# A change to a kernel

A Trainium2 kernel in raw Bass for eight cores. Each change is traced through the code before it is run; then its result is given, and at the end why.

## The inputs

From the reference program:

~~~python
D_MODEL = 1024
BATCH = 16
SEQ = 2048
DEPTH = 1
CHUNK = 64
Q_BLOCK = 128
NORM_EPS = 1e-6
NEG_INF = -1e30
DIFF_HEAD_DIM = 64
DIFF_HEADS = D_MODEL // (2 * DIFF_HEAD_DIM)
DIFF_V_DIM = 2 * DIFF_HEAD_DIM
DIFF_ROT_DIM = DIFF_HEAD_DIM // 4
ROPE_THETA = 500000.0
MLA_HEADS = 8
MLA_NOPE_DIM = 64
MLA_ROPE_DIM = 32
MLA_V_DIM = 64
MLA_Q_LORA = 3 * D_MODEL // 8
MLA_KV_LORA = D_MODEL // 4
MLA_ROPE_THETA = 10000.0
FFN_HIDDEN = ((8 * D_MODEL + 3 * 256 - 1) // (3 * 256)) * 256
PLE_DIM = 256
IN_SPLITS = (
    2 * DIFF_HEADS * DIFF_HEAD_DIM,
    2 * DIFF_HEADS * DIFF_HEAD_DIM,
    DIFF_HEADS * DIFF_V_DIM,
    MLA_Q_LORA,
    MLA_KV_LORA,
    MLA_ROPE_DIM,
    D_MODEL,
    D_MODEL,
)
IN_COLS = sum(IN_SPLITS)
IN_SPLIT_POINTS = [int(c) for c in np.cumsum(IN_SPLITS)[:-1]]
def setup_inputs(seed: int = 0) -> dict:
    key = jax.random.key(seed)
    ks = jax.random.split(key, 32)
    f32 = jnp.float32
    def nrm(k, shape, scale):
        return jax.random.normal(k, shape, f32) * scale
    def gain(k, shape):
        return 1.0 + 0.05 * jax.random.normal(k, shape, f32)
    L, D = DEPTH, D_MODEL
    return {
        "x": nrm(ks[0], (BATCH, SEQ, D), 1.0),
        "p": nrm(ks[1], (DEPTH, BATCH, SEQ, PLE_DIM), 1.0),
        "attn_norm": gain(ks[2], (L, D)),
        "w_in": nrm(ks[3], (L, D, IN_COLS), D ** -0.5),
        "b_gate": nrm(ks[4], (L, 2, D), 0.1),
        "lam_q1": nrm(ks[5], (L, DIFF_HEAD_DIM), 0.1),
        "lam_k1": nrm(ks[6], (L, DIFF_HEAD_DIM), 0.1),
        "lam_q2": nrm(ks[7], (L, DIFF_HEAD_DIM), 0.1),
        "lam_k2": nrm(ks[8], (L, DIFF_HEAD_DIM), 0.1),
        "diff_subln": gain(ks[9], (L, DIFF_V_DIM)),
        "w_o_diff": nrm(ks[10], (L, DIFF_HEADS * DIFF_V_DIM, D), (DIFF_HEADS * DIFF_V_DIM) ** -0.5),
        "q_norm": gain(ks[11], (L, MLA_Q_LORA)),
        "w_uq": nrm(ks[12], (L, MLA_Q_LORA, MLA_HEADS * (MLA_NOPE_DIM + MLA_ROPE_DIM)), MLA_Q_LORA ** -0.5),
        "kv_norm": gain(ks[13], (L, MLA_KV_LORA)),
        "w_ukv": nrm(ks[14], (L, MLA_KV_LORA, MLA_HEADS * (MLA_NOPE_DIM + MLA_V_DIM)), MLA_KV_LORA ** -0.5),
        "w_o_mla": nrm(ks[15], (L, MLA_HEADS * MLA_V_DIM, D), (MLA_HEADS * MLA_V_DIM) ** -0.5),
        "w_out": nrm(ks[16], (L, D, D), D ** -0.5),
        "ffn_norm": gain(ks[17], (L, D)),
        "w_ffn_gate": nrm(ks[18], (L, D, FFN_HIDDEN), D ** -0.5),
        "w_ffn_up": nrm(ks[19], (L, D, FFN_HIDDEN), D ** -0.5),
        "w_ffn_down": nrm(ks[20], (L, FFN_HIDDEN, D), FFN_HIDDEN ** -0.5),
        "ple_norm": gain(ks[21], (L, D)),
        "w_ple_gate": nrm(ks[22], (L, D, D), D ** -0.5),
        "b_ple_gate": nrm(ks[23], (L, D), 0.1),
        "w_ple": nrm(ks[24], (L, PLE_DIM, D), PLE_DIM ** -0.5),
        "final_norm": gain(ks[25], (D,)),
    }
~~~

## The kernel

This version passes the check below. Parts that the changes do not touch are left out, as marked.

~~~python
import math
from contextlib import ExitStack
import numpy as np
import ml_dtypes
import concourse.bass as bass
import concourse.mybir as mybir
from concourse.bass_utils import run_bass_kernel_spmd
F32 = mybir.dt.float32
BF16 = mybir.dt.bfloat16
AF = mybir.ActivationFunctionType
ALU = mybir.AluOpType
AX = mybir.AxisListType
NCORES = 8
SEQ_PER_CORE = 2
SQ = 2048
D = 1024
NT = 16
# ... lines 18 to 28 left out
SPANS = [(i,) for i in range(8)] + [(0, 1), (2, 3), (4, 5, 6)]
# ... lines 30 to 32 left out
class Banks:
    def __init__(self):
        self.n = [0] * len(SPANS)
        self.filled = [0] * len(SPANS)
        self.at = {}
        self.user = {}
    def begin(self, key, r, counted=True):
        before = sorted({self.user[b] for b in SPANS[r] if b in self.user})
        self.n[r] += 1
        self.filled[r] += counted
        self.at[key] = (r, self.filled[r], self.n[r])
        for b in SPANS[r]:
            self.user[b] = (r, self.n[r])
        return before
def build_program(nseq=SEQ_PER_CORE):
# ... lines 48 to 50 left out
    x_d = din("x", [nseq, SQ, D])
    p_d = din("p", [nseq, SQ, 256])
    y_d = nc.dram_tensor("y", [nseq, SQ, D], F32, kind="ExternalOutput").ap()
    w_in_d = din("w_in", [D, IN_COLS])
    w_od_d = din("w_o_diff", [1024, D])
# ... lines 56 to 58 left out
    w_om_d = din("w_o_mla", [512, D])
    w_out_d = din("w_out", [D, D])
    w_g_d = din("w_ffn_gate", [D, FF])
    w_u_d = din("w_ffn_up", [D, FF])
    w_d_d = din("w_ffn_down", [FF, D])
    w_pg_d = din("w_ple_gate", [D, D])
    w_pl_d = din("w_ple", [256, D])
    g_attn_d = din("attn_norm", [D])
    g_ffn_d = din("ffn_norm", [D])
    g_ple_d = din("ple_norm", [D])
    g_fin_d = din("final_norm", [D])
    b_ple_d = din("b_ple_gate", [D])
# ... lines 71 to 77 left out
    tab_d = din("rope_tabs", [4, 128, SQ])
# ... lines 79 to 81 left out
    G = ExitStack()
    with G:
        arena = G.enter_context(nc.sbuf_tensor("arena", [128, 207872 // 2], BF16))
        abase = nc.lookup_mloc(arena).addr
        def at(name, off, shape, dt):
            return nc.alloc_sbuf_tensor_at(name, list(shape), dt, offset=abase + off)
# ... lines 88 to 110 left out
        nstat = const("nstat", [128, 64], F32)
# ... lines 112 to 114 left out
        hT = at("hT", R0, [128, 8, SQ], BF16)
        odT = at("odT", R0 + 32768, [128, 8, SQ], BF16)
        latT = odT
        omT = at("omT", R0 + 65536, [128, 4, SQ], BF16)
        x1 = at("x1", R0, [128, NT, D], F32)
        Z = R0 + 81920
        gbcA = at("gbcA", Z, [128, D], F32)
        hnA = [at("hnA%d" % i, Z + 4096 + 2048 * i, [128, D], BF16) for i in range(2)]
        junkA = at("junkA", Z + 8192, [128, D], BF16)
        xsA = [at("xsA%d" % i, Z + 10240 + 4096 * i, [128, D], F32) for i in range(3)]
        z = Z
# ... lines 126 to 133 left out
        Ct = zat("Ct", [128, SQ], F32)
        St = zat("St", [128, SQ], F32)
        Vbuf = zat("Vbuf", [128, 8704], BF16)
        QT = [zat("QT%d" % i, [128, SQ], BF16) for i in range(2)]
        KT = [zat("KT%d" % i, [128, SQ], BF16) for i in range(2)]
# ... lines 139 to 143 left out
        odn = [zat("odn%d" % i, [128, 4, 128], BF16) for i in range(2)]
        omn = [zat("omn%d" % i, [128, 4, 64], BF16) for i in range(2)]
        rsq = zat("rsq", [128, 512], F32)
        rstd = zat("rstdl", [128, 512], F32)
        assert z <= 207872, z
        latf = [Vbuf[:, j * 1024:(j + 1) * 1024].bitcast(F32) for j in range(5)]
        sqs = [Vbuf[:, 5120 + j * 512:5120 + (j + 1) * 512] for j in range(5)]
        Vm = Vbuf[:, 0:16 * 8 * 66].rearrange("p (t h d) -> p t h d", t=16, h=8)
        Vd = Vbuf[:, 0:16 * 4 * 130].rearrange("p (t h d) -> p t h d", t=16, h=4)
# ... lines 153 to 165 stand in the diff
        pbf = [at("pbf%d" % i, g0 + 10240 + 512 * i, [128, 256], BF16) for i in range(2)]
        bbc = at("bbc", g0 + 11264, [128, D], F32)
        gfb = at("gfb", g0 + 15360, [128, D], F32)
        gt = [[at("gt%d%d" % (k, i), g0 + 19456 + 2048 * (3 * i + k), [128, 512], F32) for k in range(3)]
              for i in range(2)]
        junkG = at("junkG", g0 + 31744, [128, D], BF16)
        ys = [at("ys%d" % i, g0 + 33792 + 4096 * i, [128, D], F32) for i in range(2)]
        gbcG = at("gbcG", g0 + 41984, [128, D], F32)
        hnG = [at("hnG%d" % i, Z + 32768 + 2048 * i, [128, D], BF16) for i in range(2)]
        junkN = at("junkN", Z + 36864, [128, D], BF16)
        gbc = {"A": gbcA, "E": gbcE, "G": gbcG}
        hns = {"A": hnA, "E": hnE, "G": hnG}
        junks = {"A": junkA, "E": junkE, "G": junkN}
        NORM = {"A": 0, "E": 1, "G": 2}
        psum = G.enter_context(nc.psum_tensor("ps", [128, 4096], F32))
        ptr_bf = psum[:, 3584:4096].bitcast(BF16)
        accd = psum[:, 2048:3584].rearrange("p (b n) -> p b n", b=3)[:, :, 0:387].rearrange("p b (k d) -> p b k d", k=3)
        def bk(b):
            return psum[:, b * 512:(b + 1) * 512]
# ... lines 185 to 188 left out
        def sem(name):
            return G.enter_context(nc.semaphore(name))
        full = [sem("full%d" % i) for i in range(11)]
        back = [sem("back%d" % i) for i in range(11)]
        wfull = [sem("wfull%d" % i) for i in range(3)]
        d_const = sem("d_const")
        d_gbc = sem("d_gbc")
        d_xsA = [sem("d_xsA%d" % i) for i in range(3)]
        d_xsD = [sem("d_xsD%d" % i) for i in range(2)]
# ... lines 198 to 208 left out
        n_rstd = sem("n_rstd")
        n_hn = sem("n_hn")
# ... lines 211 to 217 left out
        c_mg = sem("c_mg")
# ... lines 219 to 234 left out
        for s in range(nseq):
# ... lines 236 to 244 left out
            for nh in range(2):
                plan_load(("wo", s, nh), 1)
            for half in range(2):
                for fb in range(11):
                    plan_load(("gu", s, half, fb), 2)
                for nq in range(4):
                    plan_load(("dn", s, half, nq), 1)
            for nh in range(2):
                plan_load(("pg", s, nh), 1)
# ... lines 254 to 269 left out
        def w_gu(s, half, fb):
            return parts(("gu", s, half, fb), (8, 256), (8, 256))
# ... lines 272 to 335 left out
        def pe_prog(e):
            def use(key, b, counted=True):
                for r, n in B.begin(key, b, counted):
                    e.wait_ge(back[r], n)
# ... lines 340 to 342 left out
            def transposes(key, s, st, t):
                T = (s * 3 + NORM[st]) * NT + t
                use(key, TRP)
                e.wait_ge(n_hn, T + 1)
                src = hns[st][t % 2]
                for c in range(8):
                    i = e.transpose(out=ptr_bf[:, c * 128:(c + 1) * 128], in_=src[:, c * 128:(c + 1) * 128],
                                    identity=ident[:])
                i.then_inc(full[TRP], 1)
            def pe_norm(s, st):
                for t in range(NT):
                    transposes(("n" + st, s, t), s, st, t)
            def wait_tile(key):
                b, _, n = B.at[key]
                e.wait_ge(back[b], n)
# ... lines 358 to 427 left out
            def beside(s, kind, what):
# ... lines 429 to 431 left out
                elif what[0] == "mp":
                    _, h, tb = what
                    cs = slice(tb * 512, (tb + 1) * 512)
# ... lines 435 to 452 left out
                elif what[0] == "dp":
                    _, h, tb, n, part = what
                    cs = slice(tb * 512, (tb + 1) * 512)
# ... lines 456 to 461 left out
                    for c in range(4 * part, 4 * part + 4):
                        ins = e.matmul(bk(b), lhsT=wx[:, c, :], rhs=hT[:, c, cs], start=c == 0, stop=c == 7)
# ... lines 464 to 473 left out
            def pe_attn(s, g):
# ... lines 475 to 480 left out
                def score(k):
# ... lines 482 to 487 left out
                    for kt, q0, col in tiles:
                        for m in range(1 if kind == "m" else 2):
                            rows = slice(0, 96) if kind == "m" else slice(64 * m, 64 * m + 64)
# ... lines 491 to 497 left out
                        if diag and kind == "d":
                            for m in range(2):
                                ins = masked(pair(r)[:, 512 * m + col:512 * m + 512], slice(64 * m, 64 * m + 64), 0)
                    ins.then_inc(full[r], 1)
                def meet(k):
                    h, qt, first, last, tiles = st[k]
# ... lines 504 to 532 left out
            def pe_c(s):
                k = 0
                for j in range(8):
                    wga, wgb, wod, wom = w_c(s, j)
                    wait_w(("c", s, j))
                    for tb in range(NB):
                        cs = slice(tb * 512, (tb + 1) * 512)
# ... lines 540 to 542 left out
                        for n, (wx, src, nk) in enumerate(((wga, hT, 8), (wgb, hT, 8), (wod, odT, 8), (wom, omT, 4))):
                            if n == 2 and j == 0 and tb:
                                wait_tile(("fin", s, "d", 7, tb))
# ... lines 546 to 549 left out
                    w_last[("c", s, j)] = B.at[("c", s, j, 3, 3)][:2]
            def pe_d(s):
                wo = [parts(("wo", s, nh), (8, 512))[0] for nh in range(2)]
                wait_w(("wo", s, 0))
                wait_w(("wo", s, 1))
                for t in range(NT):
                    if t % 4 == 0:
                        e.wait_ge(c_mg, s * 32 + 28 + t // 4 + 1)
                    for nh in range(2):
# ... lines 559 to 564 stand in the diff
                k = 0
                for half in range(2):
                    for fb in range(11):
                        wg, wu = w_gu(s, half, fb)
                        wait_w(("gu", s, half, fb))
                        for fc in range(2):
                            for tbh in range(2):
                                tb = 2 * half + tbh
                                cs = slice(tb * 512, (tb + 1) * 512)
                                if fb == 0 and fc == 0:
                                    for t in range(4 * tb, 4 * tb + 4):
                                        wait_tile(("nE", s, t))
                                for n, wx in enumerate((wg, wu)):
                                    b = RING[k % 7]
                                    k += 1
# ... lines 580 to 585 stand in the diff
                        wait_w(("dn", s, half, nq))
                        for tl in range(8):
                            if nq == 0 and tl % 4 == 0:
                                wait_tile(("gu", s, half, 10, 1, tl // 4, 1))
                            b = RING[k % 7]
                            k += 1
                            use(("dn", s, half, nq, tl), b)
                            group(bk(b)[:, 0:256], [(hid[:, f, tl * 128:(tl + 1) * 128], wd[:, f, :]) for f in range(NF)],
                                  full[b])
                        w_last[("dn", s, half, nq)] = B.at[("dn", s, half, nq, 7)][:2]
            def pe_g(s):
                pe_norm(s, "G")
                for t in range(NT):
                    use(("pt", s, t), TRP)
                    e.wait_ge(p_bf, s * NT + t + 1)
                    for c in range(2):
                        ins = e.transpose(out=ptr_bf[:, c * 128:(c + 1) * 128], in_=pbf[t % 2][:, c * 128:(c + 1) * 128],
                                          identity=ident[:])
                    ins.then_inc(full[TRP], 1)
                wpg = [parts(("pg", s, nh), (8, 512))[0] for nh in range(2)]
# ... lines 606 to 610 left out
                for t in range(NT):
                    ts_ = slice(t * 128, (t + 1) * 128)
                    for nh in range(2):
                        ns = slice(nh * 512, (nh + 1) * 512)
                        b = RING[k % 7]
                        use(("pg", s, t, nh), b)
                        wait_tile(("pt", s, t))
                        group(bk(b), [(h2T[:, c, ts_], wpg[nh][:, c, :]) for c in range(8)], full[b])
                        b = RING[(k + 1) % 7]
                        k += 2
                        use(("pl", s, t, nh), b)
                        group(bk(b), [(pT[:, c, ts_], wpl[:, c, ns]) for c in range(2)], full[b])
                for nh in range(2):
                    w_last[("pg", s, nh)] = B.at[("pg", s, NT - 1, nh)][:2]
                w_last[("pl", s)] = B.at[("pl", s, NT - 1, 1)][:2]
            e.wait_ge(d_const, 160)
            e.wait_ge(c_dve, 2)
            for s in range(nseq):
                pe_norm(s, "A")
                pe_latents(s)
                pe_vm(s)
                pe_attn(s, 0)
                for g in range(2):
                    pe_vd(s, g)
# ... lines 635 to 641 stand in the diff
            own = 0
            def filled(key):
                b, n, _ = B.at[key]
                e.wait_ge(full[b], n)
                return b
# ... lines 647 to 654 stand in the diff
                            e.wait_ge(d_xsA[t % 3], xs_count(s, t))
                            src = xsA[t % 3][:]
                        else:
                            gone(("d", s, t, 1) if st == "E" else ("dn", s, 1, 3, 7))
                            src = x1[:, t, :]
                        if T >= 16:
                            e.wait_ge(n_hn, T - 15)
                        if T:
                            e.wait_ge(n_sq, T)
# ... lines 664 to 673 stand in the diff
                        b = filled(("lat", s, tb, j))
                        if j == 0 and s * NB + tb:
                            e.wait_ge(l_lat, (s * NB + tb) * 5)
                        e.activation(out=latf[j], in_=bk(b), func=AF.Copy)
                        e.activation(out=sqs[j], in_=bk(b), func=AF.Square).then_inc(back[b], 1)
                    for n, nrm in enumerate((384.0, 256.0)):
                        b = filled(("ssq", s, tb, n))
                        e.wait_ge(l_lat, (s * NB + tb) * 5 + (0, 3)[n])
                        e.activation(out=rsq[:], in_=bk(b), func=AF.Sqrt, scale=1.0 / nrm, bias=EPS).then_inc(back[b], 1)
            def act_vm(s):
                e.wait_ge(l_lat, (s + 1) * 20)
                for t in range(0, NT, 2):
                    b = filled(("vm", s, t))
                    e.activation(out=Vm[:, t, :, 0:64], in_=bk(b).rearrange("p (h d) -> p h d", h=8),
                                 func=AF.Copy).then_inc(back[b], 1)
            def act_attn(s, g):
                kind, _ = GROUPS[g]
                for k, (h, qt, _, _, tiles) in enumerate(ST[g], step0(s, g)):
                    r = filled(("sc", k))
# ... lines 693 to 700 left out
                    e.activation(out=p, in_=sc, func=AF.Exp, scale=SC_M if kind == "m" else SC_D).then_inc(back[r], 1)
            def act_vd(s, g):
                for t in range(0, NT, 2):
                    b = filled(("vd", s, g, t))
                    e.activation(out=Vd[:, t, :, 0:128], in_=bk(b).rearrange("p (h d) -> p h d", h=4),
                                 func=AF.Copy).then_inc(back[b], 1)
            def act_c(s):
                for j in range(8):
                    for tb in range(NB):
                        K = s * 32 + j * 4 + tb
                        if K >= 2:
                            e.wait_ge(c_mg, K - 1)
                        for n in range(2):
                            b = filled(("c", s, j, tb, n))
                            e.activation(out=mc[K % 2][n][:], in_=bk(b), func=AF.Sigmoid,
                                         bias=vecs[:, 8 * n + j:8 * n + j + 1]).then_inc(back[b], 1)
            def act_f(s):
                before = []
                for half in range(2):
                    for fb in range(11):
                        for fc in range(2):
                            for tbh in range(2):
                                b = filled(("gu", s, half, fb, fc, tbh, 0))
                                if len(before) >= 3:
# ... lines 725 to 730 stand in the diff
                    e.activation(out=pT[:, :, t * 128:(t + 1) * 128],
                                 in_=ptr_bf[:, 0:256].rearrange("p (c t) -> p c t", c=2),
                                 func=AF.Copy).then_inc(back[b], 1)
                for t in range(NT + 1):
                    if t < NT:
                        for nh in range(2):
                            n = (s * NT + t) * 2 + nh
                            gone(("pg", s, t, nh))
                            e.activation(out=gt[n % 2][1][:], in_=gt[n % 2][0][:], func=AF.Sigmoid).then_inc(g_sig, 1)
                    if t > 0:
                        T = s * NT + t - 1
                        e.wait_ge(g_x3, 2 * (T + 1))
                        if T >= 16:
                            e.wait_ge(q_y, T - 15)
                        if T:
                            e.wait_ge(q_sq, T)
                        c = 4 * (T % 16)
                        e.activation(out=junkG[:], in_=x1[:, t - 1, :], func=AF.Square,
                                     accum_out=stat[:, c:c + 1]).then_inc(q_sq, 1)
            e.wait_ge(c_lam, 1)
# ... lines 751 to 757 stand in the diff
                for g in range(2):
# ... lines 759 to 767 stand in the diff
            def filled(key):
                b, n, _ = B.at[key]
                e.wait_ge(full[b], n)
                return b
            def gone(key):
                b, _, n = B.at[key]
                e.wait_ge(back[b], n)
            def chain(ins):
                nonlocal own
# ... lines 777 to 798 stand in the diff
                    e.wait_ge(full[b], n)
                e.memset(wslot[loads[("lat", s)][0]][:, 5120:6144], 0.0).then_inc(z_kr, 1)
                e.wait_ge(d_tab, (4 * s + 2) * 16)
                for tb in range(NB):
                    cs = slice(tb * 512, (tb + 1) * 512)
                    b = filled(("lat", s, tb, 5))
                    e.tensor_tensor(out=ubf[tb % 2][:], in0=bk(b), in1=St[:, cs], op=ALU.mult)
                    e.tensor_tensor(out=rt1[tb % 2][:], in0=bk(b), in1=Ct[:, cs], op=ALU.mult).then_inc(back[b], 1)
                    b = filled(("krp", s, tb))
                    gone(("lat", s, tb, 5))
                    for i in range(2):
                        ins = e.tensor_tensor(out=KT[i][64:96, cs], in0=bk(b)[64:96, :], in1=rt1[tb % 2][64:96, :],
                                              op=ALU.add)
                    ins.then_inc(back[b], 1)
                    for n, (js, col) in enumerate((((0, 1, 2), 16), ((3, 4), 19))):
                        gone(("ssq", s, tb, n))
                        chain(e.reciprocal(out=rstd[:], in_=rsq[:]))
                        for i, j in enumerate(js):
                            e.scalar_tensor_tensor(out=latT[:, j, cs], in0=latf[j], scalar=vecs[:, col + i:col + i + 1],
                                                   in1=rstd[:], op0=ALU.mult, op1=ALU.mult).then_inc(l_lat, 1)
            def dve_vm(s):
                e.wait_ge(l_lat, (s + 1) * 20)
                e.memset(Vm[:, :, :, 64:65], 1.0).then_inc(v_one, 1)
                for t in range(1, NT, 2):
                    b = filled(("vm", s, t))
                    e.tensor_copy(out=Vm[:, t, :, 0:64],
                                  in_=bk(b).rearrange("p (h d) -> p h d", h=8)).then_inc(back[b], 1)
            nu = 0
            def finish(s, kind, h, qt):
                b = filled(("fin", s, kind, h, qt))
                src = bk(b).bitcast(BF16)
                qs = slice(qt * 512, (qt + 1) * 512)
                if kind == "m":
                    ro = 64 * (h % 2)
                    e.tensor_copy(out=omT[ro:ro + 64, h // 2, qs], in_=src[ro:ro + 64, 0:512]).then_inc(back[b], 1)
                else:
                    e.tensor_scalar(out=odT[:, h, qs], in0=src[:, 0:512], scalar1=vecs[:, 21:22], scalar2=None,
                                    op0=ALU.mult).then_inc(back[b], 1)
            def beside(s, kind, what):
                nonlocal nu
                if what[0] == "fin":
                    finish(s, kind, *what[1:])
                elif what[0] == "mp":
                    _, h, tb = what
                    cs = slice(tb * 512, (tb + 1) * 512)
                    b = filled(("kn", s, h, tb))
                    e.tensor_copy(out=KT[h % 2][0:64, cs], in_=bk(b)[0:64, :]).then_inc(back[b], 1)
                    b = filled(("uq", s, h, tb))
                    e.tensor_tensor(out=ubf[nu % 2][0:96, :], in0=bk(b)[0:96, :], in1=St[0:96, cs], op=ALU.mult)
                    e.tensor_tensor(out=rt1[nu % 2][0:96, :], in0=bk(b)[0:96, :], in1=Ct[0:96, cs],
                                    op=ALU.mult).then_inc(back[b], 1)
                elif what[0] == "mr":
                    _, h, tb = what
                    cs = slice(tb * 512, (tb + 1) * 512)
                    b = filled(("mr", s, h, tb))
                    gone(("uq", s, h, tb))
                    e.tensor_tensor(out=QT[h % 2][0:96, cs], in0=bk(b)[0:96, :], in1=rt1[nu % 2][0:96, :],
                                    op=ALU.add).then_inc(back[b], 1)
                    nu += 1
                elif what[0] == "dp":
                    _, h, tb, n, part = what
                    if part:
                        cs = slice(tb * 512, (tb + 1) * 512)
                        b = filled(("dp", s, h, tb, n))
                        if (h, tb, n) == (0, 0, 0):
                            e.wait_ge(d_tab, (4 * s + 4) * 16)
                        e.tensor_tensor(out=ubf[nu % 2][:], in0=bk(b), in1=St[:, cs], op=ALU.mult)
                        e.tensor_tensor(out=rt1[nu % 2][:], in0=bk(b), in1=Ct[:, cs], op=ALU.mult).then_inc(back[b], 1)
                else:
                    _, h, tb, n = what
                    cs = slice(tb * 512, (tb + 1) * 512)
                    b = filled(("dr", s, h, tb, n))
                    gone(("dp", s, h, tb, n))
                    e.tensor_tensor(out=(KT, QT)[n][h % 2][:, cs], in0=bk(b), in1=rt1[nu % 2][:],
                                    op=ALU.add).then_inc(back[b], 1)
                    nu += 1
            def dve_attn(s, g):
# ... lines 876 to 878 left out
                def block(k):
# ... lines 880 to 882 left out
                    if kind == "m":
# ... lines 884 to 886 left out
                        if n % 32 >= 2:
                            filled(("fin", s, "m", (n % 32 - 2) // 4, (n - 2) % 4))
                        e.tensor_tensor(out=omn[n % 2][:], in0=accm(a)[:, :, 0:64],
                                        in1=rc.unsqueeze(2).broadcast_to([128, 4, 64]),
                                        op=ALU.mult).then_inc(back[a], 1)
                    else:
                        e.reciprocal(out=rcs[:, 0:6].rearrange("p (b k) -> p b k", b=2), in_=accd[:, 0:2, :, 128])
                        chain(e.reciprocal(out=rcs[:, 6:8], in_=accd[:, 2, 0:2, 128]))
                        e.tensor_tensor(out=onm[:, 0:6, :].rearrange("p (b k) d -> p b k d", b=2),
                                        in0=accd[:, 0:2, :, 0:128],
                                        in1=rcs[:, 0:6].rearrange("p (b k) -> p b k", b=2).unsqueeze(3).broadcast_to(
                                            [128, 2, 3, 128]), op=ALU.mult)
                        e.tensor_tensor(out=onm[:, 6:8, :], in0=accd[:, 2, 0:2, 0:128],
                                        in1=rcs[:, 6:8].unsqueeze(2).broadcast_to([128, 2, 128]),
                                        op=ALU.mult).then_inc(back[AC], 1)
                def part(what, h, qt):
                    n = s * 32 + h * 4 + qt
                    c = 4 * (n % 4)
                    if what == "sum":
                        gone(("acc", s, "d", h, qt))
                        chain(e.scalar_tensor_tensor(out=odf[:], in0=onm[:, 4:8, :], scalar=neglam, in1=onm[:, 0:4, :],
                                                     op0=ALU.mult, op1=ALU.add))
                        chain(e.tensor_tensor(out=onm[:, 0:4, :], in0=odf[:], in1=odf[:], op=ALU.mult))
                        e.tensor_reduce(out=fstat[:, c:c + 4], in_=onm[:, 0:4, :], axis=AX.X, op=ALU.add).then_inc(f_var, 1)
                    else:
                        e.wait_ge(f_rs, n + 1)
                        if n % 32 >= 2:
                            filled(("fin", s, "d", (n % 32 - 2) // 4, (n - 2) % 4))
                        e.scalar_tensor_tensor(out=odn[n % 2][:], in0=odf[:], scalar=1.0 - LAM_INIT,
                                               in1=fstat[:, 32 + c:36 + c].unsqueeze(2).broadcast_to([128, 4, 128]),
                                               op0=ALU.mult, op1=ALU.mult).then_inc(f_out, 1)
# ... lines 918 to 927 left out
            def dve_vd(s, g):
                e.memset(Vd[:, :, :, 128:129], 1.0).then_inc(v_one, 1)
                for t in range(1, NT, 2):
                    b = filled(("vd", s, g, t))
                    e.tensor_copy(out=Vd[:, t, :, 0:128],
                                  in_=bk(b).rearrange("p (h d) -> p h d", h=4)).then_inc(back[b], 1)
# ... lines 934 to 936 left out
            def dve_c(s):
                for j in range(8):
                    for tb in range(NB):
# ... lines 940 to 942 left out
                            for h, qt in ORDER[2][1]:
                                finish(s, "d", h, qt)
                        for n, (gate, out) in enumerate(((sa, m1), (sb, m2))):
                            gone(("c", s, j, tb, n))
                            b = filled(("c", s, j, tb, 2 + n))
                            e.tensor_tensor(out=out[:], in0=bk(b), in1=gate[:], op=ALU.mult).then_inc(back[b], 1)
                        gone(("c", s, j, tb, 2))
                        gone(("c", s, j, tb, 3))
# ... lines 951 to 963 stand in the diff
                    for fb in range(11):
                        for fc in range(2):
                            for tbh in range(2):
                                gone(("gu", s, half, fb, fc, tbh, 0))
                                b = filled(("gu", s, half, fb, fc, tbh, 1))
# ... lines 969 to 974 stand in the diff
                            b = filled(("dn", s, half, nq, tl))
                            e.tensor_tensor(out=x1[:, t, nq * 256:(nq + 1) * 256], in0=bk(b)[:, 0:256],
                                            in1=x1[:, t, nq * 256:(nq + 1) * 256], op=ALU.add).then_inc(back[b], 1)
            def dve_g(s):
                for t in range(NT):
                    e.wait_ge(d_pin[t % 2], 16 * (8 * s + t // 2 + 1))
                    if t >= 2:
                        filled(("pt", s, t - 2))
                    e.tensor_copy(out=pbf[t % 2][:], in_=pin[t % 2][:]).then_inc(p_bf, 1)
                    if t % 2:
                        b = filled(("pt", s, t))
                        e.tensor_copy(out=pT[:, :, t * 128:(t + 1) * 128],
                                      in_=ptr_bf[:, 0:256].rearrange("p (c t) -> p c t", c=2)).then_inc(back[b], 1)
                e.wait_ge(d_bbc, 32 * (s + 1))
                for t in range(NT + 1):
                    if t < NT:
                        for nh in range(2):
                            n = (s * NT + t) * 2 + nh
                            ns = slice(nh * 512, (nh + 1) * 512)
                            g1, g2, g3 = gt[n % 2]
                            b = filled(("pg", s, t, nh))
                            if n >= 2:
                                e.wait_ge(g_sig, n - 1)
                            e.tensor_tensor(out=g1[:], in0=bk(b), in1=bbc[:, ns], op=ALU.add).then_inc(back[b], 1)
                            e.wait_ge(g_sig, n + 1)
                            b = filled(("pl", s, t, nh))
                            e.tensor_tensor(out=g3[:], in0=bk(b), in1=g2[:], op=ALU.mult).then_inc(back[b], 1)
                            gone(("pl", s, t, nh))
                            e.tensor_tensor(out=x1[:, t, ns], in0=x1[:, t, ns], in1=g3[:], op=ALU.add).then_inc(g_x3, 1)
                    if t > 0:
                        T = s * NT + t - 1
                        c = 4 * (T % 16)
                        e.wait_ge(q_rstd, T + 1)
                        if T >= 2:
                            e.wait_ge(d_y[T % 2], 16 * (T // 2))
                        e.scalar_tensor_tensor(out=ys[T % 2][:], in0=x1[:, t - 1, :], scalar=stat[:, c + 2:c + 3],
                                               in1=gfb[:], op0=ALU.mult, op1=ALU.mult).then_inc(q_y, 1)
# ... lines 1012 to 1014 left out
            e.tensor_tensor(out=lprod[:, 0, :], in0=lamt[:, 0, :], in1=lamt[:, 1, :], op=ALU.mult)
            chain(e.tensor_tensor(out=lprod[:, 1, :], in0=lamt[:, 2, :], in1=lamt[:, 3, :], op=ALU.mult))
            e.tensor_reduce(out=lsm[:, 0:2], in_=lprod[:], axis=AX.X, op=ALU.add).then_inc(c_lam, 1)
            e.wait_ge(as_, 1)
            chain(e.tensor_tensor(out=lsm[:, 4:5], in0=lsm[:, 3:4], in1=lsm[:, 2:3], op=ALU.subtract))
            chain(e.tensor_scalar(out=lsm[:, 5:6], in0=lsm[:, 4:5], scalar1=-LAM_INIT, scalar2=None, op0=ALU.add))
            for s in range(nseq):
                dve_norm(s, "A", hT)
                dve_latents(s)
                dve_vm(s)
                dve_attn(s, 0)
                for g in range(2):
                    dve_vd(s, g)
# ... lines 1028 to 1034 stand in the diff
        def pool_prog(e):
            own = 0
            def block_rstd(s, h):
                nonlocal own
                for n in range(s * 32 + h * 4, s * 32 + h * 4 + 4):
                    c = 4 * (n % 4)
                    e.wait_ge(f_var, n + 1)
                    e.tensor_scalar(out=fstat[:, 16 + c:20 + c], in0=fstat[:, c:c + 4], scalar1=1.0 / 128, scalar2=EPS,
                                    op0=ALU.mult, op1=ALU.add).then_inc(ps, 1)
# ... lines 1044 to 1047 left out
            def rstd_of(st, c, got, n, done):
                nonlocal own
                e.wait_ge(got, n)
                e.tensor_scalar(out=st[:, c + 1:c + 2], in0=st[:, c:c + 1], scalar1=1.0 / D, scalar2=EPS, op0=ALU.mult,
                                op1=ALU.add).then_inc(ps, 1)
# ... lines 1053 to 1056 left out
            def pool_norm(s, st):
                for t in range(NT):
                    T = (s * 3 + NORM[st]) * NT + t
                    rstd_of(nstat, 4 * (T % 16), n_sq, T + 1, n_rstd)
            def load(key, *pairs):
                slot, _, before = loads[key]
                if before is not None:
                    b, n = w_last[before]
# ... lines 1065 to 1073 left out
            for s in range(nseq):
                pool_norm(s, "A")
# ... lines 1076 to 1083 left out
                def load_c(j):
                    wga, wgb, wod, wom = w_c(s, j)
                    js = slice(j * 128, (j + 1) * 128)
# ... lines 1087 to 1103 left out
                for nh in range(2):
                    load(("wo", s, nh), (parts(("wo", s, nh), (8, 512))[0], wview(w_out_d)[:, :, nh * 512:(nh + 1) * 512]))
                pool_norm(s, "E")
                wdv = w_d_d.rearrange("(f p) n -> p f n", p=128)
                for half in range(2):
                    for fb in range(11):
                        wg, wu = w_gu(s, half, fb)
                        fs = slice(fb * 256, (fb + 1) * 256)
                        load(("gu", s, half, fb), (wg, wview(w_g_d)[:, :, fs]), (wu, wview(w_u_d)[:, :, fs]))
                    for nq in range(4):
                        load(("dn", s, half, nq),
                             (parts(("dn", s, half, nq), (NF, 256))[0], wdv[:, :, nq * 256:(nq + 1) * 256]))
                pool_norm(s, "G")
                for nh in range(2):
                    load(("pg", s, nh), (parts(("pg", s, nh), (8, 512))[0], wview(w_pg_d)[:, :, nh * 512:(nh + 1) * 512]))
                load(("pl", s), (parts(("pl", s), (2, 1024))[0], wview(w_pl_d)))
                for t in range(NT):
                    T = s * NT + t
                    rstd_of(stat, 4 * (T % 16), q_sq, T + 1, q_rstd)
        def sp_prog(e):
            def gone(key):
                b, _, n = B.at[key]
                e.wait_ge(back[b], n)
            def filled(key):
                b, n, _ = B.at[key]
                e.wait_ge(full[b], n)
            for out, src in ((ident, ident_d), (pdm, pd_d), (pmm, pm_d), (maskl, maskl_d), (maskr, maskr_d), (vecs, vecs_d)):
                e.dma_start(out=out[:], in_=src).then_inc(d_const, 16)
            for i in range(4):
                e.dma_start(out=lamt[:, i, :], in_=lam_d[i].partition_broadcast(128)).then_inc(d_const, 16)
            for s in range(nseq):
# ... lines 1135 to 1138 left out
                e.dma_start(out=gbcA[:], in_=g_attn_d.partition_broadcast(128)).then_inc(d_gbc, 16)
                for t in range(NT):
                    if t >= 3:
                        e.wait_ge(n_hn, s * 48 + t - 2)
                    e.dma_start(out=xsA[t % 3][:], in_=x_d[s, t * 128:(t + 1) * 128, :]).then_inc(d_xsA[t % 3], 16)
                filled(("nA", s, NT - 1))
                e.dma_start(out=Ct[:], in_=tab_d[0]).then_inc(d_tab, 16)
                e.dma_start(out=St[:], in_=tab_d[1]).then_inc(d_tab, 16)
# ... lines 1147 to 1159 stand in the diff
                e.dma_start(out=gfb[:], in_=g_fin_d.partition_broadcast(128)).then_inc(d_bbc, 16)
                for t in range(NT):
                    if t >= 2:
                        e.wait_ge(p_bf, s * NT + t - 1)
                    e.dma_start(out=pin[t % 2][:], in_=p_d[s, t * 128:(t + 1) * 128, :]).then_inc(d_pin[t % 2], 16)
                for t in range(NT):
                    T = s * NT + t
                    e.wait_ge(q_y, T + 1)
                    e.dma_start(out=y_d[s, t * 128:(t + 1) * 128, :], in_=ys[T % 2][:]).then_inc(d_y[T % 2], 16)
# ... lines 1169 to 1187 left out
def _rope_tables():
    pos = np.arange(SQ, dtype=np.float32)
    tabs = np.zeros((4, 128, SQ), np.float32)
# ... lines 1191 to 1194 left out
    c, sn = np.cos(ang).astype(np.float32).T, np.sin(ang).astype(np.float32).T
# ... lines 1196 to 1199 left out
    c, sn = np.cos(ang).astype(np.float32).T, np.sin(ang).astype(np.float32).T
# ... lines 1201 to 1227 left out
def kernel(x, p, attn_norm, w_in, b_gate, lam_q1, lam_k1, lam_q2, lam_k2, diff_subln, w_o_diff, q_norm, w_uq,
# ... lines 1229 to 1238 left out
    vecs[:, 0:8] = bg[0].reshape(8, 128).T
    vecs[:, 8:16] = bg[1].reshape(8, 128).T
    vecs[:, 16:19] = f(q_norm)[0].reshape(3, 128).T
    vecs[:, 19:21] = f(kv_norm)[0].reshape(2, 128).T
# ... lines 1243 to 1266 left out
~~~

## The check

Each version is built for the chip and then run in the instruction-level simulator with its race detector on. The run must end, and the outputs must be finite and agree with the reference within bounds. A version can fail by a data race, a semaphore race, a deadlock, NaN or inf, wrong values, a read of memory that it has not written, or a refusal by the build. The simulator fills memory that was never written with NaN and refuses most reads of bytes that still belong to an earlier tile.

## Change 1, to the kernel above

~~~diff
--- before.py
+++ after.py
@@ -153,13 +153,13 @@
         mgT = at("mgT", Z, [128, 8, SQ], BF16)
         mc = [[at("mc%d%d" % (k, i), Z + 32768 + 2048 * (4 * i + k), [128, 512], F32) for k in range(4)]
               for i in range(2)]
-        h2T = at("h2T", Z + 49152, [128, 8, SQ], BF16)
-        xsD = [at("xsD%d" % i, Z + 49152 + 4096 * i, [128, D], F32) for i in range(2)]
+        h2T = at("h2T", Z + 51200, [128, 8, SQ], BF16)
+        xsD = [at("xsD%d" % i, Z + 43008 + 4096 * i, [128, D], F32) for i in range(2)]
         gbcE = at("gbcE", Z + 32768, [128, D], F32)
         hnE = [at("hnE%d" % i, Z + 36864 + 2048 * i, [128, D], BF16) for i in range(2)]
         junkE = at("junkE", Z + 40960, [128, D], BF16)
         hid = at("hid", R0 + 65536, [128, NF, 1024], BF16)
-        sg = [at("sg%d" % i, Z + 32768 + 2048 * i, [128, 512], F32) for i in range(3)]
+        sg = [at("sg%d" % i, Z + 43008 + 2048 * i, [128, 512], F32) for i in range(3)]
         g0 = R0 + 65536
         pT = at("pT", g0, [128, 2, SQ], BF16)
         pin = [at("pin%d" % i, g0 + 8192 + 1024 * i, [128, 256], F32) for i in range(2)]
@@ -559,6 +559,8 @@
                         b = RING[(2 * t + nh) % 7]
                         use(("d", s, t, nh), b)
                         group(bk(b), [(mgT[:, c, t * 128:(t + 1) * 128], wo[nh][:, c, :]) for c in range(8)], full[b])
+                    if t >= 2:
+                        transposes(("nE", s, t - 2), s, "E", t - 2)
                 for nh in range(2):
                     w_last[("wo", s, nh)] = B.at[("d", s, NT - 1, nh)][:2]
             def pe_f(s):
@@ -580,6 +582,9 @@
                                     use(("gu", s, half, fb, fc, tbh, n), b)
                                     group(bk(b), [(wx[:, c, fc * 128:(fc + 1) * 128], h2T[:, c, cs]) for c in range(8)],
                                           full[b])
+                                if (half, fb, fc, tbh) == (0, 0, 0, 1):
+                                    for t in (NT - 2, NT - 1):
+                                        transposes(("nE", s, t), s, "E", t)
                         w_last[("gu", s, half, fb)] = B.at[("gu", s, half, fb, 1, 1, 1)][:2]
                     for nq in range(4):
                         (wd,) = parts(("dn", s, half, nq), (NF, 256))
@@ -635,7 +640,6 @@
                     pe_attn(s, 1 + g)
                 pe_c(s)
                 pe_d(s)
-                pe_norm(s, "E")
                 pe_f(s)
                 pe_g(s)
         def act_prog(e):
@@ -647,8 +651,12 @@
             def gone(key):
                 b, _, n = B.at[key]
                 e.wait_ge(back[b], n)
-            def act_norm(s, st, dst):
-                for t in range(NT + 1):
+            def norm_out(st, s, t, dst):
+                b = filled(("n" + st, s, t))
+                e.activation(out=dst[:, :, t * 128:(t + 1) * 128], in_=ptr_bf.rearrange("p (c t) -> p c t", c=8),
+                             func=AF.Copy).then_inc(back[b], 1)
+            def act_norm(s, st, dst, lag, last):
+                for t in range(NT + lag):
                     if t < NT:
                         T = (s * 3 + NORM[st]) * NT + t
                         if st == "A":
@@ -664,10 +672,8 @@
                         c = 4 * (T % 16)
                         e.activation(out=junks[st][:], in_=src, func=AF.Square,
                                      accum_out=nstat[:, c:c + 1]).then_inc(n_sq, 1)
-                    if t % 2:
-                        b = filled(("n" + st, s, t - 1))
-                        e.activation(out=dst[:, :, (t - 1) * 128:t * 128],
-                                     in_=ptr_bf.rearrange("p (c t) -> p c t", c=8), func=AF.Copy).then_inc(back[b], 1)
+                    if t >= lag and (t - lag) % 2 == 0 and t - lag < last:
+                        norm_out(st, s, t - lag, dst)
             def act_latents(s):
                 for tb in range(NB):
                     for j in range(5):
@@ -725,6 +731,8 @@
                                     gone(before[-3])
                                 e.activation(out=sg[len(before) % 3][:], in_=bk(b), func=AF.Silu).then_inc(back[b], 1)
                                 before.append(("gu", s, half, fb, fc, tbh, 1))
+                                if len(before) == 2:
+                                    norm_out("E", s, NT - 2, h2T)
             def act_g(s):
                 for t in range(0, NT, 2):
                     b = filled(("pt", s, t))
@@ -751,7 +759,7 @@
             e.activation(out=lsm[:, 2:4], in_=lsm[:, 0:2], func=AF.Exp).then_inc(as_, 1)
             own += 1
             for s in range(nseq):
-                act_norm(s, "A", hT)
+                act_norm(s, "A", hT, 1, NT)
                 act_latents(s)
                 act_vm(s)
                 act_attn(s, 0)
@@ -759,9 +767,9 @@
                     act_vd(s, g)
                     act_attn(s, 1 + g)
                 act_c(s)
-                act_norm(s, "E", h2T)
+                act_norm(s, "E", h2T, 2, NT - 2)
                 act_f(s)
-                act_norm(s, "G", h2T)
+                act_norm(s, "G", h2T, 1, NT)
                 act_g(s)
         def dve_prog(e):
             own = 0
@@ -777,22 +785,26 @@
                 own += 1
                 ins.then_inc(vs, 1)
                 e.wait_ge(vs, own)
+            def normed(s, st, t):
+                T = (s * 3 + NORM[st]) * NT + t
+                c = 4 * (T % 16)
+                e.wait_ge(n_rstd, T + 1)
+                if t >= 2:
+                    filled(("n" + st, s, t - 2))
+                e.scalar_tensor_tensor(out=hns[st][t % 2][:], in0=xsA[t % 3][:] if st == "A" else x1[:, t, :],
+                                       scalar=nstat[:, c + 2:c + 3], in1=gbc[st][:], op0=ALU.mult,
+                                       op1=ALU.mult).then_inc(n_hn, 1)
+            def norm_out(st, s, t, dst):
+                b = filled(("n" + st, s, t))
+                e.tensor_copy(out=dst[:, :, t * 128:(t + 1) * 128],
+                              in_=ptr_bf.rearrange("p (c t) -> p c t", c=8)).then_inc(back[b], 1)
             def dve_norm(s, st, dst):
                 e.wait_ge(d_gbc, 16 * (3 * s + NORM[st] + 1))
                 for t in range(NT + 1):
                     if t < NT:
-                        T = (s * 3 + NORM[st]) * NT + t
-                        c = 4 * (T % 16)
-                        e.wait_ge(n_rstd, T + 1)
-                        if t >= 2:
-                            filled(("n" + st, s, t - 2))
-                        e.scalar_tensor_tensor(out=hns[st][t % 2][:], in0=xsA[t % 3][:] if st == "A" else x1[:, t, :],
-                                               scalar=nstat[:, c + 2:c + 3], in1=gbc[st][:], op0=ALU.mult,
-                                               op1=ALU.mult).then_inc(n_hn, 1)
+                        normed(s, st, t)
                     if t and t % 2 == 0:
-                        b = filled(("n" + st, s, t - 1))
-                        e.tensor_copy(out=dst[:, :, (t - 1) * 128:t * 128],
-                                      in_=ptr_bf.rearrange("p (c t) -> p c t", c=8)).then_inc(back[b], 1)
+                        norm_out(st, s, t - 1, dst)
             def dve_latents(s):
                 if s:
                     b, n = w_last[loads[("lat", s)][2]]
@@ -951,13 +963,21 @@
                         e.tensor_tensor(out=mgT[:, j, tb * 512:(tb + 1) * 512], in0=m1[:], in1=m2[:],
                                         op=ALU.add).then_inc(c_mg, 1)
             def dve_d(s):
-                for t in range(NT):
-                    e.wait_ge(d_xsD[t % 2], 16 * (8 * s + t // 2 + 1))
-                    for nh in range(2):
-                        ns = slice(nh * 512, (nh + 1) * 512)
-                        b = filled(("d", s, t, nh))
-                        e.tensor_tensor(out=x1[:, t, ns], in0=bk(b), in1=xsD[t % 2][:, ns],
-                                        op=ALU.add).then_inc(back[b], 1)
+                for t in range(NT + 1):
+                    if t < NT:
+                        e.wait_ge(d_xsD[t % 2], 16 * (8 * s + t // 2 + 1))
+                        for nh in range(2):
+                            ns = slice(nh * 512, (nh + 1) * 512)
+                            b = filled(("d", s, t, nh))
+                            e.tensor_tensor(out=x1[:, t, ns], in0=bk(b), in1=xsD[t % 2][:, ns],
+                                            op=ALU.add).then_inc(back[b], 1)
+                    if t:
+                        if t == 1:
+                            e.wait_ge(d_gbc, 16 * (3 * s + 2))
+                        gone(("d", s, t - 1, 1))
+                        normed(s, "E", t - 1)
+                    if t >= 2 and t % 2 and t < NT:
+                        norm_out("E", s, t - 2, h2T)
             def dve_f(s):
                 k = 0
                 for half in range(2):
@@ -969,6 +989,8 @@
                                 e.tensor_tensor(out=hid[:, 2 * fb + fc, tbh * 512:(tbh + 1) * 512], in0=bk(b),
                                                 in1=sg[k % 3][:], op=ALU.mult).then_inc(back[b], 1)
                                 k += 1
+                                if k == 2:
+                                    norm_out("E", s, NT - 1, h2T)
                     for nq in range(4):
                         for tl in range(8):
                             t = half * 8 + tl
@@ -1028,7 +1050,6 @@
                     dve_attn(s, 1 + g)
                 dve_c(s)
                 dve_d(s)
-                dve_norm(s, "E", h2T)
                 dve_f(s)
                 dve_norm(s, "G", h2T)
                 dve_g(s)
@@ -1147,13 +1168,12 @@
                 gone(("mr", s, 7, 3))
                 e.dma_start(out=Ct[:], in_=tab_d[2]).then_inc(d_tab, 16)
                 e.dma_start(out=St[:], in_=tab_d[3]).then_inc(d_tab, 16)
-                gone(("fin", s, "d", 7, 3))
+                e.wait_ge(c_mg, 32 * (s + 1))
+                e.dma_start(out=gbcE[:], in_=g_ffn_d.partition_broadcast(128)).then_inc(d_gbc, 16)
                 for t in range(NT):
                     if t >= 2:
                         gone(("d", s, t - 2, 1))
                     e.dma_start(out=xsD[t % 2][:], in_=x_d[s, t * 128:(t + 1) * 128, :]).then_inc(d_xsD[t % 2], 16)
-                e.wait_ge(c_mg, 32 * (s + 1))
-                e.dma_start(out=gbcE[:], in_=g_ffn_d.partition_broadcast(128)).then_inc(d_gbc, 16)
                 filled(("dn", s, 1, 3, 7))
                 e.dma_start(out=gbcG[:], in_=g_ple_d.partition_broadcast(128)).then_inc(d_gbc, 16)
                 e.dma_start(out=bbc[:], in_=b_ple_d.partition_broadcast(128)).then_inc(d_bbc, 16)
~~~

### Trace

1. The hunks, in order.
- Layout: h2T goes to Z+51200, xsD to Z+43008, sg to Z+43008.
- pe_d: `transposes` of tile t-2 after each group from t=2.
- pe_f: tiles 14 and 15 are transposed after the second gu pair. `pe_norm(s, "E")` is removed.
- ACT: `norm_out`, and `act_norm` with `lag` and `last`. Tile 14 is copied in act_f.
- DVE: `normed` and `norm_out` are split out. dve_d also normalises t-1 and copies odd tiles, and tile 15 is copied in dve_f. `dve_norm(s, "E", h2T)` is removed.
- SP: the c_mg wait and the gbcE load go before the xsD loads. The `gone(("fin", s, "d", 7, 3))` wait is removed.

2. Layout in bytes from Z: mgT 0..32768, gbcE 32768..36864, hnE 36864..40960, junkE 40960..43008, xsD 43008..51200, h2T 51200..83968. These six are disjoint. sg takes 43008..49152, on top of xsD. mc holds 32768..49152, under gbcE, hnE, junkE and most of xsD. hid ends at R0+65536+22*2048 = Z+28672, inside mgT and clear of gbcE. All six are now live together, so each overlap with an older buffer needs an order.

3. Does h2T still fit? Its end moves 2048 bytes, to R0+165888. R0 and part of the zat list are in left-out lines, so the total cannot be formed. The assert on z is unchanged. This remains a small open risk.

4. xsD and gbcE over mc. SP waits `e.wait_ge(c_mg, 32 * (s + 1))` before both loads. The last increment is on the DVE add that reads m1 and m2 at K=31, and DVE is a strict FIFO. The sigmoid outputs were consumed by earlier DVE multiplies, themselves gated by `gone(("c", s, j, tb, 2))` and its partner. The removed fin wait is covered: dve_c runs the remaining `finish` calls before its last c_mg increments. The order holds.

5. hnE and junkE over mc. DVE first writes hnE in dve_d at t=1, after the d_xsD wait. That DMA was itself issued after c_mg reached 32(s+1), so every mc read has completed. ACT writes junkE after `gone(("d", s, t, 1))`, a DVE increment behind the same waits.

6. sg over xsD. ACT's first sg write is in act_f. Before it, ACT passed step t=15 of act_norm, with `gone(("d", s, t, 1))` for t=15. That is the last DVE read of xsD; the read of xsD[0] for t=14 is earlier on the same queue. The overlap is ordered.

7. h2T is now written during D, over attention scratch. ACT's copy of tile 0 waits full[TRP], raised by PE after its attention and C work, and PE had waited n_hn from DVE. DVE's copies wait for the same kind of fill. x1 aliases hT and odT, not h2T. mgT is still being read by PE but ends at Z+32768.

8. Who copies each E tile?
- ACT with lag 2 and last 14: t=2 gives 0, t=4 gives 2, t=14 gives 12; t=16 gives 14, refused by `t - lag < last`. Tile 14 comes in act_f at `len(before) == 2`.
- DVE: t=3 gives 1, t=15 gives 13; t=16 fails `t < NT`. Tile 15 comes at `k == 2`, reached once, since k runs on across halves.

Every tile has exactly one back increment on TRP. For A and G, lag 1 gives 0, 2, ..., 14 as before.

9. Can D deadlock? First trips: PE runs groups 0, 1, 2, then transposes(0) needs n_hn of tile 0. DVE does adds 0, adds 1, then normed(0), which needs n_rstd from Pool, from ACT's square of tile 0, from adds 0. None of these needs group 2.
Middle, t=7: DVE adds 7; normed(6) needs nE 4 filled, which PE issues after group 6; norm_out(5) needs transposes(5), after group 7. That transpose needs n_hn of 5 (DVE step 6) and tile 4 drained, which is ACT step 6: square 6 and then norm_out(4). All are earlier events.
The d ring reuses a bank after seven groups; DVE drains those without needing the later group. No cycle appears.

10. Last trips. After group 15 PE issues transposes(13). DVE step 15 normalises 14, copies 13, and step 16 normalises 15 after nE 13 is filled. ACT squares 15 once adds 15 finish, so Pool completes `pool_norm(s, "E")` and goes on to the gu loads. PE then waits for the first gu weights, with nothing in Pool's chain up to them waiting on PE's gu work.

11. The pe_f detour. The first two gu pairs use tb 0 and 1, needing tiles 0..7. transposes(14) needs tile 13 drained (DVE step 15). transposes(15) needs tile 14 drained: ACT does this after its second Silu, whose input PE has filled already. DVE reaches norm_out(15) after two multiplies on filled banks. Does half 1 read tiles 14 and 15 too early? `wait_tile(("nE", s, t))` for t up to 15 closes this, and the keys exist by then in PE's build order.

12. hnE reuse: `filled(("n" + st, s, t - 2))` in `normed` precedes each write. Tiles 14 and 15 stay in hnE through the start of pe_f; sg now starts at 43008, above hnE. hnG and junkN, which lie over gbcE and hnE, come only after the dn phase.

13. x1 read by normed(t-1) on the same engine: the Trainium skill warns that DVE's drain does not make a read after write safe without a semaphore. `gone(("d", s, t - 1, 1))` supplies the wait. The nh=0 half was added earlier on a strict FIFO, and two later adds stand between in the loop. The n_rstd wait also goes through ACT's read of that x1 row.

14. Semaphores. d_gbc: gbcA was awaited at 3s+1 before gbcE is issued, DVE waits 16*(3s+2) at t=1, and gbcG comes after dn. The removed `dve_norm` wait is thereby replaced. nstat has 16 slots; ACT waits n_hn at T-15 before reuse, met by phase A. Bank 7 alternates ACT and DVE readers, separated by `use(key, TRP)`, so they never meet in the bank. The copies from PSUM to bf16 SBUF use the operand forms of the old code.

15. No fault was found. The riskiest access is sg over xsD, closed by ACT's wait on ("d", s, 15, 1); next is the gbcE and xsD load over mc, closed by the moved c_mg wait. The unseen total for h2T is the remaining doubt. The forecast is a pass.

Verdict before the run: it passes the check (chance of passing: 85 in 100).

### Result

The version passed the check. It also gave the right result on a Trainium2 chip.

## Why change 1 passed

A near version failed with a data race:

~~~text
RaceCondition: Single-core race (core 0)
WRITE(sg0_113) without proper synchronization with prior op READ(gbcE_108) which is DVE instruction #958, but this WRITE is only synchronized with DVE instructions through #955.
Prior Instruction I-33265 : DVE TensorScalarPtr out=[dt.bfloat16@hnE1_110_set:[[1024, 128], [1, 1024]]] in=[dt.float32@x1_64_set+15360:[[16384, 128], [1, 1024]], dt.float32@nstat_57_set+62:[[64, 128], [1, 1]], dt.float32@gbcE_108_set:[[1024, 128], [1, 1024]]] op0=AluOpType.mult reverse0=False op1=AluOpType.mult reverse1=False apply_transpose=False is_tensor_scalar_addr=False is_scalar_tensor_tensor=True is_tensor_tensor_scan=False negate_second_output=False  update:S[n_hn]++1
[cut]
~~~

From that version to this one:

~~~diff
--- before.py
+++ after.py
@@ -160,5 +160,5 @@
         junkE = at("junkE", Z + 40960, [128, D], BF16)
         hid = at("hid", R0 + 65536, [128, NF, 1024], BF16)
-        sg = [at("sg%d" % i, Z + 32768 + 2048 * i, [128, 512], F32) for i in range(3)]
+        sg = [at("sg%d" % i, Z + 43008 + 2048 * i, [128, 512], F32) for i in range(3)]
         g0 = R0 + 65536
         pT = at("pT", g0, [128, 2, SQ], BF16)
~~~

The tightest place is `sg`, which ACT first fills in `act_f`, now while the E norm is still finishing. PE issues the first two gu pairs before `transposes` of tiles 14 and 15, so a filled gu bank no longer implies that DVE has normalised tile 15. In the kernel before change 1, `pe_norm(s, "E")` waited `n_hn` for all 16 tiles before any gu matmul, and that protected `sg` at `Z + 32768`.

At that address sg0 is 32768..34816 from Z, inside gbcE (32768..36864). The message names the pair: the write of sg0 and DVE's read of gbcE in I-33265. Its `x1_64_set+15360` is tile 15 (15*1024) and `nstat_57_set+62` is c+2 with c=60. ACT's newest DVE wait there is `gone(("d", s, t, 1))` for t=15, likely instruction #955. Behind it stand `normed` of 14, `norm_out` of 13, then `normed` of 15, which fits #958.

At `Z + 43008` sg covers 43008..49152, over xsD (and mc, already consumed) and clear of gbcE, hnE and junkE. The last reader of xsD is that same final add of D, so the wait ACT already has is enough. The rule comes from the code and the message: the wait must cover the last reader of the bytes.

The trace in hindsight. The forecast was right; steps 2 and 6 decided it: sg lies over xsD, and the wait on tile 15's second add covers its last reader.

Step 4 is false in "themselves gated by `gone(("c", s, j, tb, 2))`": the multiplies wait `gone(("c", s, j, tb, n))` for n 0 and 1; keys 2 and 3 gate the add.

Step 13 is false for tile 15 in "two later adds stand between in the loop": at t=16 only tile 15's own second add does, with `normed` of 14 and `norm_out` of 13 behind it.

Step 10's claim about Pool's chain rested on left-out lines of `load`. The pass settles, for this version, step 3's doubt about h2T's end and the absence of a deadlock.

To carry over. When a norm's last tiles are moved past the start of the next stage, recheck every buffer that the next stage lays over the norm's gain and scratch: the writer's wait must cover the last reader, since a matmul fill that used to imply it may not any more.
